# Adaptive-normalised block: retention, gated linear attention, convolutional gated feed-forward, final norm

A Trainium2 kernel in Tile, and a series of changes to it. Each change is traced through the code, then its result is given.

The kernel handles 1024 prompt tokens and 64 sample tokens as three column chunks of widths 384, 384 and 320. Rows are normalised and transposed into high and low F32R pairs in `actp`, and `mm3` forms the products of split weights with three TensorE matmuls per block of 128 rows. `wload` and `wsplit` rotate weights through three slots each of `raw`, `hi` and `lo` in `wp`, while `headp`, then `attn` with `glap` or `retp`, then `ffn` take turns in the remaining SBUF. Recurrent states pass from block to block through `sbd` and `rstate`, and the eight PSUM banks are divided among four pools. Dependencies recorded on tiles and slot releases order the engines and the DMAs; no explicit semaphore is written.

## The inputs

The reference program's inputs, by name, type and shape:

~~~text
x_prompt: float32 [1, 1024, 1024]
x_sample: float32 [1, 64, 1024]
c_prompt: float32 [1, 1024]
c_sample: float32 [1, 1024]
state_ret: float32 [1, 1, 4, 128, 128]
state_gla: float32 [1, 1, 4, 64, 128]
cache_ffn_conv: float32 [1, 1, 2, 2816]
w_ada: float32 [1, 1024, 6144]
b_ada: float32 [1, 6144]
g_norm_mix: float32 [1, 1024]
w_in: float32 [1, 1024, 3600]
w_a2: float32 [1, 16, 256]
b_a2: float32 [1, 256]
g_ret_norm: float32 [1, 512]
g_gla_norm: float32 [1, 512]
w_out: float32 [1, 1024, 1024]
g_norm_ffn: float32 [1, 1024]
w_ffn_in: float32 [1, 1024, 5632]
conv_w: float32 [1, 3, 2816]
conv_b: float32 [1, 2816]
w_ffn_out: float32 [1, 2816, 1024]
g_final: float32 [1024]
~~~

## The kernel

This version passes the check below.

~~~python
from contextlib import ExitStack
import numpy as np
import concourse.bass as bass
import concourse.tile as tile
from concourse import mybir
from concourse.masks import make_identity
from concourse._compat import with_exitstack
F32 = mybir.dt.float32
F32R = mybir.dt.float32r
I32 = mybir.dt.int32
AF = mybir.ActivationFunctionType
ALU = mybir.AluOpType
PSUM = bass.MemoryType.PSUM
P = 128
D = 1024
KD = D // P
SEQ = 1024
SMP = 64
CW = 384
NC3 = 3
WID = (384, 384, 320)
FF = 2816
NF = FF // P
EPS = 1e-6
RH = 4
DK = 128
GTAU = 16.0
PAST = 512
ROPE_BASE = 10000.0
LEVELS = (64, 32, 16, 8, 4, 2, 1)
FGROUPS = (2,) * 11
C_RQ, C_RK, C_RV, C_RG, C_GQ, C_GK, C_GV, C_GR, C_GA = (
    0, 512, 1024, 1536, 2048, 2304, 2560, 3072, 3584)
LOG_G = [float(np.log1p(-(2.0 ** (-5.0 - h)))) for h in range(RH)]
@with_exitstack
def stream_step_kernel(
    ctx, tc,
    x_prompt, x_sample, c_prompt, c_sample, state_ret, state_gla, cache_ffn_conv,
    w_ada, b_ada, g_norm_mix, w_in, w_a2, b_a2, g_ret_norm, g_gla_norm, w_out,
    g_norm_ffn, w_ffn_in, conv_w, conv_b, w_ffn_out, g_final,
    t_cos, t_sin, t_dec, t_xi, t_zeta, t_mask,
    y_prompt, y_sample, o_ret_p, o_gla_p, o_cache_p, o_ret_s, o_gla_s, o_cache_s,
):
    nc = tc.nc
    V, S, G, T = nc.vector, nc.scalar, nc.gpsimd, nc.tensor
    const = ctx.enter_context(tc.tile_pool(name="const", bufs=1))
    wp = ctx.enter_context(tc.tile_pool(name="wp", bufs=3))
    actp = ctx.enter_context(tc.tile_pool(name="actp", bufs=48))
    small = ctx.enter_context(tc.tile_pool(name="small", bufs=4))
    mxg = ctx.enter_context(tc.tile_pool(name="mxg", bufs=12))
    ps_mm = ctx.enter_context(tc.tile_pool(name="ps_mm", bufs=3, space=PSUM))
    ps_sc = ctx.enter_context(tc.tile_pool(name="ps_sc", bufs=2, space=PSUM))
    ps_o = ctx.enter_context(tc.tile_pool(name="ps_o", bufs=2, space=PSUM))
    ps_st = ctx.enter_context(tc.tile_pool(name="ps_st", bufs=1, space=PSUM))
    def bank(pool=ps_mm, tag="mm"):
        return pool.tile([P, 512], F32, tag=tag, name=tag)
    ident = const.tile([P, P], F32, name="ident")
    make_identity(nc, ident)
    ones = const.tile([P, 1], F32, name="ones")
    G.memset(ones, 1.0)
    zeros = const.tile([P, 64], F32, name="zeros")
    G.memset(zeros, 0.0)
    def rows(ap):
        return ap.rearrange("(k p) -> k p", p=P)
    def wload(src, nk, ncol):
        raw = wp.tile([P, nk, ncol], F32, tag="raw", name="raw", bufs=3)
        nc.sync.dma_start(out=raw, in_=src.rearrange("(k p) c -> p k c", p=P))
        return raw
    def wsplit(raw, nk, ncol):
        hi = wp.tile([P, nk, ncol], F32R, tag="hi", name="hi", bufs=3)
        lo = wp.tile([P, nk, ncol], F32R, tag="lo", name="lo", bufs=3)
        S.copy(out=hi, in_=raw)
        V.tensor_tensor(out=lo, in0=raw, in1=hi.bitcast(F32), op=ALU.subtract)
        return hi, lo
    def weights(src, nk, ncol):
        return wsplit(wload(src, nk, ncol), nk, ncol)
    def mm3(out, trip):
        n = len(trip)
        for i, (sh, sl, mh, ml) in enumerate(trip):
            T.matmul(out, sh, mh, start=(i == 0), stop=False)
            T.matmul(out, sh, ml, start=False, stop=False)
            T.matmul(out, sl, mh, start=False, stop=(i == n - 1))
    def act_pair():
        return (actp.tile([P, CW], F32R, tag="act", name="act_hi"),
                actp.tile([P, CW], F32R, tag="act", name="act_lo"))
    def rsqrt(v, n, tag):
        ii = small.tile([P, n], I32, tag=tag + "i", name=tag + "i", bufs=2)
        V.tensor_scalar(out=ii, in0=v.bitcast(I32), scalar1=1, scalar2=None,
                        op0=ALU.logical_shift_right)
        jj = small.tile([P, n], I32, tag=tag + "j", name=tag + "j", bufs=2)
        V.tensor_scalar(out=jj, in0=ii, scalar1=-1, scalar2=0x5F3759DF,
                        op0=ALU.mult, op1=ALU.add)
        r = jj.bitcast(F32)
        for it in range(3):
            a = small.tile([P, n], F32, tag=f"{tag}a", name=tag + "a", bufs=2)
            V.scalar_tensor_tensor(out=a, in0=v, scalar=-0.5, in1=r, op0=ALU.mult, op1=ALU.mult)
            V.tensor_tensor(out=a, in0=a, in1=r, op=ALU.mult)
            r2 = small.tile([P, n], F32, tag=f"{tag}r", name=tag + "r", bufs=3)
            V.scalar_tensor_tensor(out=r2, in0=a, scalar=1.5, in1=r, op0=ALU.add, op1=ALU.mult)
            r = r2
        return r
    NV1 = 92
    v1r = const.tile([NV1, P], F32, name="v1r")
    off = {}
    at = 0
    for name, src, n in (("cp", c_prompt[0], 8), ("cs", c_sample[0], 8), ("bada", b_ada[0], 48),
                         ("gmix", g_norm_mix[0], 8), ("gret", g_ret_norm[0], 4),
                         ("ggla", g_gla_norm[0], 4), ("gffn", g_norm_ffn[0], 8),
                         ("ba2", b_a2[0], 2)):
        nc.scalar.dma_start(out=v1r[at:at + n, :], in_=rows(src))
        off[name] = at
        at += n
    NV1 = at
    v1 = const.tile([P, NV1], F32, name="v1")
    pv = bank(ps_st, "st")
    T.transpose(out=pv[:, 0:NV1], in_=v1r[0:NV1, :], identity=ident[0:NV1, 0:NV1])
    V.tensor_copy(out=v1, in_=pv[:, 0:NV1])
    def vec(name, i=0, n=1):
        return v1[:, off[name] + i:off[name] + i + n]
    csil = const.tile([P, KD, 2], F32, name="csil")
    S.activation(out=csil.rearrange("p k j -> p j k"),
                 in_=v1[:, off["cp"]:off["cp"] + 16].rearrange("p (j k) -> p j k", j=2),
                 func=AF.Silu)
    A1 = const.tile([P, KD, 2], F32, name="A1")
    B1 = const.tile([P, KD, 2], F32, name="B1")
    A2 = const.tile([P, KD, 2], F32, name="A2")
    B2 = const.tile([P, KD, 2], F32, name="B2")
    G1 = const.tile([P, KD, 2], F32, name="G1")
    G2 = const.tile([P, KD, 2], F32, name="G2")
    bp1 = const.tile([P, 48], F32, name="bp1")
    V.tensor_scalar(out=bp1, in0=vec("bada", 0, 48), scalar1=1.0, scalar2=None, op0=ALU.add)
    def mod_write(dst, k, which, psum):
        col = which * 8 + k
        if which in (1, 4):
            g = vec("gmix" if which == 1 else "gffn", k)
            V.tensor_scalar(out=dst[:, k, :], in0=psum, scalar1=bp1[:, col:col + 1], scalar2=g,
                            op0=ALU.add, op1=ALU.mult)
        else:
            V.tensor_scalar(out=dst[:, k, :], in0=psum, scalar1=vec("bada", col), scalar2=None,
                            op0=ALU.add)
    def load_x(c, k2):
        xt = wp.tile([P, 3, 256], F32, tag="raw", name="xt", bufs=3)
        cs = slice(k2 * 256, (k2 + 1) * 256)
        nb = 3 if c < 2 else 2
        nc.sync.dma_start(out=xt[:, 0:nb, :], in_=x_prompt[0, c * CW:c * CW + nb * P, cs]
                          .rearrange("(j p) d -> p j d", p=P))
        if c == 2:
            G.memset(xt[SMP:P, 2, :], 0.0)
            nc.sync.dma_start(out=xt[0:SMP, 2, :], in_=x_sample[0, :, cs])
        return xt
    attn_ctx = ExitStack()
    headp = attn_ctx.enter_context(tc.tile_pool(name="headp", bufs=1, reuse_waits="tile"))
    attn = None
    xs = {}
    def load_chunk(c):
        for t in range(c * 3, c * 3 + 3):
            xt = headp.tile([P, D], F32, tag="xs", name="xs", bufs=9)
            if t < 8:
                nc.sync.dma_start(out=xt, in_=x_prompt[0, t * P:(t + 1) * P, :])
            else:
                G.memset(xt[SMP:P, :], 0.0)
                nc.sync.dma_start(out=xt[0:SMP, :], in_=x_sample[0])
            xs[t] = xt
    def norm_chunk(c):
        ssq = small.tile([P, 3], F32, tag="ssq", name="ssq", bufs=3)
        for j in range(3):
            junk = wp.tile([P, D], F32, tag="lo", name="junk", bufs=3)
            S.activation(out=junk, in_=xs[c * 3 + j], func=AF.Square, accum_out=ssq[:, j:j + 1])
        vv = small.tile([P, 3], F32, tag="vv", name="vv", bufs=3)
        V.tensor_scalar(out=vv, in0=ssq, scalar1=1.0 / D, scalar2=EPS, op0=ALU.mult, op1=ALU.add)
        rstd = rsqrt(vv, 3, "n")
        for j in range(3):
            V.tensor_scalar(out=xs[c * 3 + j], in0=xs[c * 3 + j], scalar1=rstd[:, j:j + 1],
                            scalar2=None, op0=ALU.mult)
    def ada_load(which, q):
        c0 = which * D + q * 256
        out = []
        for k4 in range(2):
            wa = headp.tile([P, 4, 256], F32, tag="wa", name="wa", bufs=6)
            nc.sync.dma_start(out=wa, in_=w_ada[0, k4 * 512:(k4 + 1) * 512, c0:c0 + 256]
                              .rearrange("(k p) c -> p k c", p=P))
            out.append(wa)
        return out
    def mod_pe(which, dst, q):
        wa = ada_load(which, q)
        pm = bank(ps_st, "st")
        for i in range(2):
            for kk in range(KD):
                T.matmul(pm[:, 2 * i:2 * i + 2], wa[kk // 4][:, kk % 4, i * P:(i + 1) * P],
                         csil[:, kk, :], start=(kk == 0), stop=(kk == KD - 1))
        for i in range(2):
            mod_write(dst, q * 2 + i, which, pm[:, 2 * i:2 * i + 2])
    def mod_dve(which, dst, q, quick):
        wa = ada_load(which, q)
        accs = [headp.tile([P, 256], F32, tag=f"acc{j}", name=f"acc{j}", bufs=2)
                for j in range(2)]
        for kk in range(KD):
            for j in range(2):
                w = wa[kk // 4][:, kk % 4, :]
                if kk == 0:
                    V.tensor_scalar(out=accs[j], in0=w, scalar1=csil[:, kk, j:j + 1],
                                    scalar2=None, op0=ALU.mult)
                else:
                    V.scalar_tensor_tensor(out=accs[j], in0=w, scalar=csil[:, kk, j:j + 1],
                                           in1=accs[j], op0=ALU.mult, op1=ALU.add)
        pm = bank(ps_st, "st")
        if quick:
            for i in range(2):
                for j in range(2):
                    T.matmul(pm[:, 2 * i + j:2 * i + j + 1], accs[j][:, i * P:(i + 1) * P], ones,
                             start=True, stop=True)
            src = pm
        else:
            for i in range(2):
                for j in range(2):
                    n = 2 * i + j
                    T.transpose(out=pm[:, n * P:(n + 1) * P], in_=accs[j][:, i * P:(i + 1) * P],
                                identity=ident)
            src = small.tile([P, 4], F32, tag="msum", name="msum", bufs=2)
            V.tensor_reduce(out=src, in_=pm.rearrange("p (n q) -> p n q", q=P),
                            axis=mybir.AxisListType.X, op=ALU.add)
        for i in range(2):
            mod_write(dst, q * 2 + i, which, src[:, 2 * i:2 * i + 2])
    h = [[None] * KD for _ in range(NC3)]
    def make_h(c, k):
        pt = bank(ps_sc, "sc")
        for j in range(3):
            T.transpose(out=pt[:, j * P:(j + 1) * P], in_=xs[c * 3 + j][:, k * P:(k + 1) * P],
                        identity=ident)
        hf = headp.tile([P, CW], F32, tag="hf", name="hf", bufs=3)
        for lo_, hi_, j in (((0, CW, 0),) if c < 2 else ((0, 256, 0), (256, CW, 1))):
            V.tensor_scalar(out=hf[:, lo_:hi_], in0=pt[:, lo_:hi_], scalar1=A1[:, k, j:j + 1],
                            scalar2=B1[:, k, j:j + 1], op0=ALU.mult, op1=ALU.add)
        hh, hl = act_pair()
        S.copy(out=hh, in_=hf)
        G.tensor_tensor(out=hl, in0=hf, in1=hh.bitcast(F32), op=ALU.subtract)
        h[c][k] = (hh, hl)
    load_chunk(0)
    norm_chunk(0)
    for q in range(4):
        mod_dve(1, A1, q, True)
        mod_pe(0, B1, q)
        if q in (1, 2):
            load_chunk(q)
            norm_chunk(q)
        for k in (2 * q, 2 * q + 1):
            make_h(0, k)
    for c in (1, 2):
        for k in range(KD):
            make_h(c, k)
    def win(c0, ncol=P, k0=0, nk=KD):
        return weights(w_in[0, k0 * P:(k0 + nk) * P, c0:c0 + ncol], nk, ncol)
    def proj(c0, evac, src=None, acts=None):
        hi, lo = win(c0) if src is None else src
        for c in range(NC3):
            ps = bank()
            w = WID[c]
            a = (acts or h)[c]
            mm3(ps[:, 0:w], [(hi[:, k, :], lo[:, k, :], a[k][0][:, 0:w], a[k][1][:, 0:w])
                             for k in range(KD)])
            evac(c, w, ps)
    mix = [[None] * KD for _ in range(NC3)]
    def gate_evac(m):
        def f(c, w, ps):
            mt = mxg.tile([P, CW], F32, tag="mx", name="mix", bufs=12)
            S.activation(out=mt[:, 0:w], in_=ps[:, 0:w], func=AF.Silu)
            mix[c][m] = mt
        return f
    def late_gate(m):
        def f(c, w, ps):
            gt = attn.tile([P, CW], F32, tag="t1", name="gate", bufs=3)
            S.activation(out=gt[:, 0:w], in_=ps[:, 0:w], func=AF.Silu)
            mt = mix[c][m]
            V.tensor_tensor(out=mt[:, 0:w], in0=mt[:, 0:w], in1=gt[:, 0:w], op=ALU.mult)
        return f
    for m in range(4):
        proj(C_GR + m * P, gate_evac(4 + m))
    for which, dst in ((2, G1), (4, A2), (3, B2), (5, G2)):
        for q in range(4):
            mod_dve(which, dst, q, False)
    attn_ctx.close()
    attn_ctx = ExitStack()
    attn = attn_ctx.enter_context(tc.tile_pool(name="attn", bufs=3, reuse_waits="tile"))
    gla_ctx = ExitStack()
    glap = gla_ctx.enter_context(tc.tile_pool(name="glap", bufs=3, reuse_waits="tile"))
    tmask = glap.tile([P, 128 + 64 * len(LEVELS)], I32, name="tmask", bufs=1)
    wa2 = glap.tile([32, 256], F32, name="wa2", bufs=1)
    nc.scalar.dma_start(out=tmask, in_=t_mask)
    for r in range(2):
        nc.scalar.dma_start(out=wa2[16 * r:16 * r + 16, :], in_=w_a2[0])
    qbd = []
    for i in range(3):
        z = glap.tile([P, 3, 2, 64], F32, name=f"qbd{i}", bufs=1)
        G.memset(z, 0.0)
        qbd.append(z)
    sbd = []
    for i in range(3):
        z = glap.tile([P, 2, P], F32, name=f"sbd{i}", bufs=1)
        G.memset(z, 0.0)
        sbd.append(z)
    rga = wp.tile([P, KD, 16], F32, tag="rga", name="rga", bufs=1)
    nc.sync.dma_start(out=rga, in_=w_in[0, :, C_GA:C_GA + 16].rearrange("(k p) c -> p k c", p=P))
    wga = wp.tile([P, KD, 32], F32R, tag="wga", name="wga", bufs=1)
    wgb = wp.tile([P, KD, 32], F32R, tag="wgb", name="wgb", bufs=1)
    S.copy(out=wga[:, :, 0:16], in_=rga)
    V.tensor_tensor(out=wga[:, :, 16:32], in0=rga, in1=wga[:, :, 0:16].bitcast(F32),
                    op=ALU.subtract)
    S.copy(out=wgb[:, :, 0:16], in_=rga)
    S.copy(out=wgb[:, :, 16:32], in_=zeros[:, 0:1, None].broadcast_to([P, KD, 16]))
    ga = []
    for c in range(NC3):
        w = WID[c]
        ps = bank()
        for k in range(KD):
            T.matmul(ps[0:32, 0:w], wga[:, k, :], h[c][k][0][:, 0:w], start=(k == 0), stop=False)
            T.matmul(ps[0:32, 0:w], wgb[:, k, :], h[c][k][1][:, 0:w], start=False,
                     stop=(k == KD - 1))
        gt = glap.tile([32, CW], F32, tag="ga", name="ga", bufs=3)
        S.copy(out=gt[:, 0:w], in_=ps[0:32, 0:w])
        ga.append(gt)
    def vproj(c0):
        u = [win(c0, 256, 0, 4), win(c0, 256, 4, 4)]
        vt = []
        for c in range(NC3):
            v = attn.tile([P, 3, 256], F32, tag="v", name="v", bufs=3)
            for j in range(3):
                ps = bank()
                trip = []
                for k in range(KD):
                    hi, lo = u[k // 4]
                    a = h[c][k]
                    sl = slice(j * P, (j + 1) * P)
                    trip.append((a[0][:, sl], a[1][:, sl], hi[:, k % 4, :], lo[:, k % 4, :]))
                mm3(ps[:, 0:256], trip)
                S.copy(out=v[:, j, :], in_=ps[:, 0:256])
            vt.append(v)
        return vt
    def ragged(tag, pool=None):
        t = (pool or attn).tile([P, CW], F32, tag=tag, name=tag, bufs=3)
        return t
    def gla_pair(p):
        bt = []
        for c in range(NC3):
            w = WID[c]
            px = bank(ps_sc, "sc")
            T.matmul(px[:, 0:w], wa2[:, p * P:(p + 1) * P], ga[c][:, 0:w], start=True, stop=True)
            e = attn.tile([P, CW], F32, tag="t1", name="e", bufs=3)
            mn = attn.tile([P, CW], F32, tag="t2", name="mn", bufs=3)
            S.activation(out=e[:, 0:w], in_=px[:, 0:w], func=AF.Abs, bias=vec("ba2", p))
            V.tensor_scalar(out=mn[:, 0:w], in0=px[:, 0:w], scalar1=vec("ba2", p), scalar2=0.0,
                            op0=ALU.add, op1=ALU.min)
            S.activation(out=e[:, 0:w], in_=e[:, 0:w], func=AF.Exp, scale=-1.0)
            S.activation(out=e[:, 0:w], in_=e[:, 0:w], func=AF.Ln, bias=1.0)
            if w < CW:
                G.memset(mn[:, w:CW], 0.0)
            G.tensor_tensor(out=mn[:, 0:w], in0=mn[:, 0:w], in1=e[:, 0:w], op=ALU.subtract)
            b = glap.tile([P, CW], F32, tag="b", name="b", bufs=3)
            for j in range(3):
                sl = slice(j * P, (j + 1) * P)
                V.tensor_tensor_scan(out=b[:, sl], data0=ones.broadcast_to([P, P]),
                                     data1=mn[:, sl], initial=0.0, op0=ALU.mult, op1=ALU.add)
            bt.append(b)
        qt, kt = [], []
        def ev(lst, tag, scale):
            def f(c, w, ps):
                t = attn.tile([P, CW], F32, tag=tag, name=tag, bufs=3)
                if w < CW:
                    G.memset(t[:, w:CW], 0.0)
                if scale is None:
                    V.tensor_copy(out=t[:, 0:w], in_=ps[:, 0:w])
                else:
                    V.tensor_scalar(out=t[:, 0:w], in0=ps[:, 0:w], scalar1=scale, scalar2=None,
                                    op0=ALU.mult)
                lst.append(t)
            return f
        proj(C_GQ + p * P, ev(qt, "q", 0.125))
        proj(C_GK + p * P, ev(kt, "k", None))
        vt = vproj(C_GV + p * 256)
        sst = None
        for c in range(NC3):
            q, k, b, v = qt[c], kt[c], bt[c], vt[c]
            b3 = b.rearrange("p (j t) -> p j t", t=P)
            att = glap.tile([P, 3, 2, P], F32, tag="att", name="att", bufs=1)
            G.memset(att, 0.0)
            for hd in range(2):
                r = slice(hd * 64, hd * 64 + 64)
                pd = bank(ps_sc, "sc")
                for j in range(3):
                    T.matmul(pd[:, j * P:(j + 1) * P], k[r, j * P:(j + 1) * P],
                             q[r, j * P:(j + 1) * P], start=True, stop=True)
                V.copy_predicated(
                    out=att[:, :, hd, :],
                    mask=tmask[:, 0:P][:, None, :].broadcast_to([P, 3, P]),
                    data=pd[:, 0:CW].rearrange("p (j t) -> p j t", t=P))
            for li, cc in enumerate(LEVELS):
                nb = CW // (2 * cc)
                bv = b.rearrange("p (n t) -> p n t", t=2 * cc)
                dd = attn.tile([P, CW], F32, tag="t1", name="dd", bufs=3)
                dv = dd.rearrange("p (n t) -> p n t", t=2 * cc)
                G.tensor_tensor(out=dv, in0=bv,
                                in1=bv[:, :, cc - 1:cc].broadcast_to([P, nb, 2 * cc]),
                                op=ALU.subtract)
                S.activation(out=dv[:, :, 0:cc], in_=dv[:, :, 0:cc], func=AF.Exp,
                             scale=-1.0 / GTAU)
                S.activation(out=dv[:, :, cc:2 * cc], in_=dv[:, :, cc:2 * cc], func=AF.Exp,
                             scale=1.0 / GTAU)
                kk = attn.tile([P, CW], F32, tag="t2", name="kk", bufs=3)
                V.tensor_tensor(out=kk, in0=k, in1=dd, op=ALU.mult)
                z = qbd[li % 3]
                qv = q.rearrange("p (j n two t) -> p j n two t", j=3, two=2, t=cc)
                d5 = dd.rearrange("p (j n two t) -> p j n two t", j=3, two=2, t=cc)
                for hd in range(2):
                    r = slice(hd * 64, hd * 64 + 64)
                    zo = z[r, :, hd, :].rearrange("p j (n t) -> p j n t", t=cc)
                    V.tensor_tensor(out=zo, in0=qv[r, :, :, 1, :], in1=d5[r, :, :, 1, :],
                                    op=ALU.mult)
                pl = bank(ps_sc, "sc")
                for j in range(3):
                    T.matmul(pl[:, j * P:(j + 1) * P], kk[:, j * P:(j + 1) * P],
                             z[:, j, :, :], start=True, stop=True)
                ao = att.rearrange("p j h (n two t) -> p (j h) n two t", two=2, t=cc)
                mo = 128 + 64 * li
                V.copy_predicated(
                    out=ao[:, :, :, 1, :],
                    mask=tmask[:, mo:mo + 64].rearrange("p (n t) -> p n t", t=cc)[:, None, :, :]
                    .broadcast_to([P, 6, 64 // cc, cc]),
                    data=pl[:, 0:CW].rearrange("p (g n t) -> p g n t", g=6, t=cc))
            qe = attn.tile([P, CW], F32, tag="qe", name="qe", bufs=2)
            S.activation(out=qe, in_=b, func=AF.Exp, scale=1.0 / GTAU)
            G.tensor_tensor(out=qe, in0=qe, in1=q, op=ALU.mult)
            eL = small.tile([P, 3], F32, tag="eL", name="eL", bufs=2)
            S.activation(out=eL, in_=b3[:, :, P - 1], func=AF.Exp, scale=1.0 / GTAU)
            kh = attn.tile([P, CW], F32, tag="t1", name="kh", bufs=3)
            kh3 = kh.rearrange("p (j t) -> p j t", t=P)
            G.tensor_tensor(out=kh3, in0=b3, in1=b3[:, :, P - 1:P].broadcast_to([P, 3, P]),
                            op=ALU.subtract)
            S.activation(out=kh, in_=kh, func=AF.Exp, scale=-1.0 / GTAU)
            V.tensor_tensor(out=kh, in0=kh, in1=k, op=ALU.mult)
            pk = bank(ps_sc, "sc")
            for j in range(3):
                T.transpose(out=pk[:, j * P:(j + 1) * P], in_=kh[:, j * P:(j + 1) * P],
                            identity=ident)
            khT = attn.tile([P, CW], F32, tag="kT", name="khT", bufs=2)
            V.tensor_copy(out=khT, in_=pk[:, 0:CW])
            on = attn.tile([P, 3, 2, P], F32, tag="on", name="on", bufs=1)
            st = small.tile([P, 6, 6], F32, tag="bst", name="bst", bufs=2)
            mv = small.tile([P, 6, 2], F32, tag="bmv", name="bmv", bufs=2)
            for j in range(3):
                gi = c * 3 + j
                if gi == 8:
                    sst = sbd[2]
                    for hd in range(2):
                        nc.sync.dma_start(out=sst[hd * 64:hd * 64 + 64, hd, :],
                                          in_=state_gla[0, 0, 2 * p + hd])
                po = bank(ps_o, "o")
                if sst is not None:
                    T.matmul(po[:, 0:256], qe[:, j * P:(j + 1) * P], sst, start=True, stop=False)
                for hd in range(2):
                    T.matmul(po[:, hd * P:(hd + 1) * P], att[:, j, hd, :],
                             v[:, j, hd * P:(hd + 1) * P], start=(sst is None),
                             stop=(sst is None or hd == 1))
                S.copy(out=on[:, j, :, :], in_=po[:, 0:256])
                for hd in range(2):
                    V.bn_stats(out=st[:, 2 * j + hd, :], in_=on[:, j, hd, :])
                    V.bn_aggr(out=mv[:, 2 * j + hd, :], in_=st[:, 2 * j + hd, :])
                pst = bank(ps_st, "st")
                T.matmul(pst[:, 0:256], khT[:, j * P:(j + 1) * P], v[:, j, :], start=True,
                         stop=True)
                ns = sbd[gi % 2]
                for hd in range(2):
                    r = slice(hd * 64, hd * 64 + 64)
                    if sst is None:
                        V.tensor_copy(out=ns[r, hd, :], in_=pst[r, hd * P:(hd + 1) * P])
                    else:
                        V.scalar_tensor_tensor(out=ns[r, hd, :], in0=sst[r, hd, :], scalar=eL[r, j:j + 1],
                                               in1=pst[r, hd * P:(hd + 1) * P], op0=ALU.mult,
                                               op1=ALU.add)
                sst = ns
                if gi >= 7:
                    dst = o_gla_p if gi == 7 else o_gla_s
                    for hd in range(2):
                        nc.sync.dma_start(out=dst[0, 0, 2 * p + hd],
                                          in_=ns[hd * 64:hd * 64 + 64, hd, :])
            ms = small.tile([P, 6], F32, tag="ms", name="ms", bufs=2)
            V.tensor_tensor(out=ms, in0=mv[:, :, 0], in1=mv[:, :, 0], op=ALU.mult)
            V.scalar_tensor_tensor(out=ms, in0=ms, scalar=EPS, in1=mv[:, :, 1], op0=ALU.add,
                                   op1=ALU.add)
            rs = rsqrt(ms, 6, "g")
            for j in range(3):
                for hd in range(2):
                    i = 2 * j + hd
                    V.tensor_scalar(out=on[:, j, hd, :], in0=on[:, j, hd, :],
                                    scalar1=rs[:, i:i + 1], scalar2=None, op0=ALU.mult)
            w = WID[c]
            for hd in range(2):
                pt = bank(ps_sc, "sc")
                for j in range(3):
                    T.transpose(out=pt[:, j * P:(j + 1) * P], in_=on[:, j, hd, :], identity=ident)
                mt = mix[c][4 + 2 * p + hd]
                V.scalar_tensor_tensor(out=mt[:, 0:w], in0=pt[:, 0:w],
                                       scalar=vec("ggla", 2 * p + hd), in1=mt[:, 0:w],
                                       op0=ALU.mult, op1=ALU.mult)
    def ret_head(hd, vt, vo):
        qt, kt = [], []
        def ev(lst, tag):
            def f(c, w, ps):
                s0 = c * CW
                t1 = attn.tile([P, CW], F32, tag="t1", name="t1", bufs=3)
                t2 = attn.tile([P, CW], F32, tag="t2", name="t2", bufs=3)
                V.tensor_tensor(out=t1[:, 0:w], in0=ps[:, 0:w], in1=tcos[:, s0:s0 + w],
                                op=ALU.mult)
                V.tensor_tensor(out=t2[0:64, 0:w], in0=ps[64:128, 0:w],
                                in1=tsin[64:128, s0:s0 + w], op=ALU.mult)
                V.tensor_tensor(out=t2[64:128, 0:w], in0=ps[0:64, 0:w],
                                in1=tsin[0:64, s0:s0 + w], op=ALU.mult)
                t = attn.tile([P, CW], F32, tag=tag, name=tag, bufs=3)
                if w < CW:
                    G.memset(t[:, w:CW], 0.0)
                G.tensor_tensor(out=t[:, 0:w], in0=t1[:, 0:w], in1=t2[:, 0:w], op=ALU.add)
                lst.append(t)
            return f
        proj(C_RQ + hd * P, ev(qt, "q"))
        proj(C_RK + hd * P, ev(kt, "k"))
        g = LOG_G[hd]
        sst = None
        for c in range(NC3):
            q, k, v = qt[c], kt[c], vt[c]
            psc = bank(ps_sc, "sc")
            for j in range(3):
                sl = slice(j * P, (j + 1) * P)
                T.matmul(psc[:, sl], k[:, sl], q[:, sl], start=True, stop=True)
            att = attn.tile([P, 3, P], F32, tag="qs", name="ratt", bufs=2)
            V.tensor_tensor(out=att, in0=psc[:, 0:CW].rearrange("p (j t) -> p j t", t=P),
                            in1=tdec[:, hd, None, :].broadcast_to([P, 3, P]), op=ALU.mult)
            qx = attn.tile([P, 3, P], F32, tag="qe", name="qx", bufs=2)
            G.tensor_tensor(out=qx, in0=q.rearrange("p (j t) -> p j t", t=P),
                            in1=txi[:, hd, None, :].broadcast_to([P, 3, P]), op=ALU.mult)
            pk = bank(ps_sc, "sc")
            for j in range(3):
                sl = slice(j * P, (j + 1) * P)
                T.transpose(out=pk[:, sl], in_=k[:, sl], identity=ident)
            kz = attn.tile([P, CW], F32, tag="kT", name="kz", bufs=2)
            if c < 2:
                S.activation(out=kz, in_=pk[:, 0:CW], func=AF.Copy, scale=tzeta[:, hd:hd + 1])
            else:
                S.activation(out=kz[:, 0:256], in_=pk[:, 0:256], func=AF.Copy,
                             scale=tzeta[:, hd:hd + 1])
                S.activation(out=kz[:, 256:CW], in_=pk[:, 256:CW], func=AF.Copy,
                             scale=tzeta[:, RH + hd:RH + hd + 1])
            on = attn.tile([P, 3, P], F32, tag="on", name="ron", bufs=1)
            st = small.tile([P, 3, 6], F32, tag="bst", name="bst", bufs=2)
            mv = small.tile([P, 3, 2], F32, tag="bmv", name="bmv", bufs=2)
            po = bank(ps_o, "o")
            for j in range(3):
                gi = c * 3 + j
                sl = slice(j * P, (j + 1) * P)
                if gi == 8:
                    sst = small.tile([P, P], F32, tag="state", name="rstate", bufs=4)
                    nc.sync.dma_start(out=sst, in_=state_ret[0, 0, hd])
                T.matmul(po[:, sl], att[:, j, :], v[:, j, vo:vo + P], start=True,
                         stop=(sst is None))
                if sst is not None:
                    T.matmul(po[:, sl], qx[:, j, :], sst, start=False, stop=True)
                S.copy(out=on[:, j, :], in_=po[:, sl])
                V.bn_stats(out=st[:, j, :], in_=on[:, j, :])
                V.bn_aggr(out=mv[:, j, :], in_=st[:, j, :])
                pst = bank(ps_st, "st")
                T.matmul(pst[:, 0:P], kz[:, sl], v[:, j, vo:vo + P], start=True, stop=True)
                ns = small.tile([P, P], F32, tag="state", name="rstate", bufs=4)
                if sst is None:
                    V.tensor_copy(out=ns, in_=pst[:, 0:P])
                else:
                    gl = float(np.exp(g * (P if gi < 8 else SMP)))
                    V.scalar_tensor_tensor(out=ns, in0=sst, scalar=gl, in1=pst[:, 0:P],
                                           op0=ALU.mult, op1=ALU.add)
                sst = ns
                if gi >= 7:
                    nc.sync.dma_start(out=(o_ret_p if gi == 7 else o_ret_s)[0, 0, hd], in_=ns)
            ve = small.tile([P, 3], F32, tag="ve", name="ve", bufs=2)
            V.tensor_scalar(out=ve, in0=mv[:, :, 1], scalar1=EPS, scalar2=None, op0=ALU.add)
            rs = rsqrt(ve, 3, "r")
            for j in range(3):
                V.tensor_scalar(out=on[:, j, :], in0=on[:, j, :],
                                scalar1=mv[:, j, 0:1], scalar2=rs[:, j:j + 1], op0=ALU.subtract,
                                op1=ALU.mult)
            pt = bank(ps_sc, "sc")
            for j in range(3):
                T.transpose(out=pt[:, j * P:(j + 1) * P], in_=on[:, j, :], identity=ident)
            w = WID[c]
            mt = retp.tile([P, CW], F32, tag="mx", name="mix", bufs=12)
            S.activation(out=mt[:, 0:w], in_=pt[:, 0:w], func=AF.Copy, scale=vec("gret", hd))
            mix[c][hd] = mt
    for p in range(2):
        gla_pair(p)
    gla_ctx.close()
    retp = attn_ctx.enter_context(tc.tile_pool(name="retp", bufs=1, reuse_waits="tile"))
    tcos = retp.tile([P, SEQ + SMP], F32, name="tcos")
    tsin = retp.tile([P, SEQ + SMP], F32, name="tsin")
    tdec = retp.tile([P, RH, P], F32, name="tdec")
    txi = retp.tile([P, RH, P], F32, name="txi")
    tzeta = retp.tile([P, 2 * RH], F32, name="tzeta")
    nc.sync.dma_start(out=tcos, in_=t_cos)
    nc.sync.dma_start(out=tsin, in_=t_sin)
    nc.sync.dma_start(out=tdec, in_=t_dec)
    nc.sync.dma_start(out=txi, in_=t_xi[None, :, :].broadcast_to([P, RH, P]))
    nc.sync.dma_start(out=tzeta, in_=t_zeta)
    for hp in range(2):
        vt = vproj(C_RV + hp * 256)
        for i in range(2):
            ret_head(2 * hp + i, vt, i * P)
    for hd in range(RH):
        proj(C_RG + hd * P, late_gate(hd))
    mxs = [[None] * KD for _ in range(NC3)]
    for c in range(NC3):
        w = WID[c]
        for k in range(KD):
            mh, ml = act_pair()
            S.copy(out=mh[:, 0:w], in_=mix[c][k][:, 0:w])
            G.tensor_tensor(out=ml[:, 0:w], in0=mix[c][k][:, 0:w], in1=mh[:, 0:w].bitcast(F32),
                            op=ALU.subtract)
            mxs[c][k] = (mh, ml)
    attn_ctx.close()
    ffn = ctx.enter_context(tc.tile_pool(name="ffn", bufs=2, reuse_waits="tile"))
    cwr = ffn.tile([88, P], F32, name="cwr", bufs=1)
    nc.scalar.dma_start(out=cwr[0:66, :], in_=conv_w[0].rearrange("j (f p) -> (j f) p", p=P))
    nc.scalar.dma_start(out=cwr[66:88, :], in_=rows(conv_b[0]))
    chr_ = ffn.tile([44, P], F32, name="chr", bufs=1)
    nc.scalar.dma_start(out=chr_, in_=cache_ffn_conv[0, 0].rearrange("j (f p) -> (j f) p", p=P))
    cw = ffn.tile([P, 88], F32, name="cw", bufs=1)
    ch = ffn.tile([P, 44], F32, name="ch", bufs=1)
    pv = bank(ps_st, "st")
    T.transpose(out=pv[:, 0:88], in_=cwr, identity=ident[0:88, 0:88])
    T.transpose(out=pv[:, 88:132], in_=chr_, identity=ident[0:44, 0:44])
    V.tensor_copy(out=cw, in_=pv[:, 0:88])
    V.tensor_copy(out=ch, in_=pv[:, 88:132])
    tails = ffn.tile([P, 2, 2, NF], F32, name="tails", bufs=1)
    x2 = [[None] * KD for _ in range(NC3)]
    h2 = [[None] * KD for _ in range(NC3)]
    wo = [weights(w_out[0, :, m * P:(m + 1) * P], KD, P) for m in range(0)]
    def parts(c):
        return ((0, WID[c], 0),) if c < 2 else ((0, 256, 0), (256, 320, 1))
    for c in range(NC3):
        w = WID[c]
        for k in range(KD):
            if k % 2 == 0:
                xr = load_x(c, k // 2)
            pt = bank(ps_sc, "sc")
            for j in range(3):
                T.transpose(out=pt[:, j * P:(j + 1) * P], in_=xr[:, j, (k % 2) * P:(k % 2 + 1) * P],
                            identity=ident)
            xt = (mxg if k < 4 else ffn).tile([P, CW], F32, tag="mx", name="x2", bufs=12)
            S.copy(out=xt[:, 0:w], in_=pt[:, 0:w])
            x2[c][k] = xt
        sqs = ffn.tile([P, CW], F32, tag="sqs", name="sqs", bufs=2)
        for m in range(KD):
            hi, lo = weights(w_out[0, :, m * P:(m + 1) * P], KD, P)
            ps = bank()
            mm3(ps[:, 0:w], [(hi[:, k, :], lo[:, k, :], mxs[c][k][0][:, 0:w],
                              mxs[c][k][1][:, 0:w]) for k in range(KD)])
            xt = x2[c][m]
            for a, b, j in parts(c):
                V.scalar_tensor_tensor(out=xt[:, a:b], in0=ps[:, a:b], scalar=G1[:, m, j:j + 1],
                                       in1=xt[:, a:b], op0=ALU.mult, op1=ALU.add)
            if m == 0:
                S.activation(out=sqs[:, 0:w], in_=xt[:, 0:w], func=AF.Square)
            else:
                sq = ffn.tile([P, CW], F32, tag="yf", name="sq", bufs=2)
                S.activation(out=sq[:, 0:w], in_=xt[:, 0:w], func=AF.Square)
                G.tensor_tensor(out=sqs[:, 0:w], in0=sqs[:, 0:w], in1=sq[:, 0:w], op=ALU.add)
        pn = bank(ps_st, "st")
        vv = small.tile([P, 3], F32, tag="vv", name="vv", bufs=3)
        if w < CW:
            G.memset(sqs[:, w:CW], 0.0)
        for j in range(3):
            T.matmul(pn[:, j:j + 1], sqs[:, j * P:(j + 1) * P], ones, start=True, stop=True)
        V.tensor_scalar(out=vv, in0=pn[:, 0:3], scalar1=1.0 / D, scalar2=EPS, op0=ALU.mult,
                        op1=ALU.add)
        rstd = rsqrt(vv, 3, "n")
        pb = bank(ps_o, "o")
        for j in range(3):
            T.matmul(pb[:, j * P:(j + 1) * P], rstd[:, j:j + 1].broadcast_to([P, P]), ident,
                     start=True, stop=True)
        for k in range(KD):
            tt = ffn.tile([P, CW], F32, tag="cv", name="tt", bufs=2)
            hh, hl = act_pair()
            for a, b, j in parts(c):
                V.scalar_tensor_tensor(out=tt[:, a:b], in0=x2[c][k][:, a:b],
                                       scalar=A2[:, k, j:j + 1], in1=pb[:, a:b], op0=ALU.mult,
                                       op1=ALU.mult)
                S.activation(out=hh[:, a:b], in_=tt[:, a:b], func=AF.Identity,
                             bias=B2[:, k, j:j + 1])
                V.scalar_tensor_tensor(out=hl[:, a:b], in0=tt[:, a:b], scalar=B2[:, k, j:j + 1],
                                       in1=hh[:, a:b].bitcast(F32), op0=ALU.add, op1=ALU.subtract)
            h2[c][k] = (hh, hl)
    AB = SEQ + SMP + 4
    SS = SEQ + 2
    def cwv(j, f):
        return cw[:, j * NF + f:j * NF + f + 1]
    def ffn_tile(f):
        ab = ffn.tile([P, AB], F32, tag="ab", name="ab", bufs=2)
        G.memset(ab[:, 0:2], 0.0)
        G.tensor_copy(out=ab[:, SS:SS + 2],
                      in_=ch.rearrange("p (j f) -> p j f", j=2)[:, :, f])
        def eva(c, w, ps):
            if c < 2:
                S.copy(out=ab[:, 2 + c * CW:2 + c * CW + w], in_=ps[:, 0:w])
            else:
                S.copy(out=ab[:, 2 + 768:2 + SEQ], in_=ps[:, 0:256])
                S.copy(out=ab[:, SS + 2:SS + 2 + SMP], in_=ps[:, 256:320])
        proj(f * P, eva, src=weights(w_ffn_in[0, :, f * P:(f + 1) * P], KD, P), acts=h2)
        cv = ffn.tile([P, AB], F32, tag="cv", name="cv", bufs=2)
        n = AB - 2
        V.tensor_scalar(out=cv[:, 0:n], in0=ab[:, 0:n], scalar1=cwv(0, f),
                        scalar2=cw[:, 66 + f:67 + f], op0=ALU.mult, op1=ALU.add)
        V.scalar_tensor_tensor(out=cv[:, 0:n], in0=ab[:, 1:n + 1], scalar=cwv(1, f),
                               in1=cv[:, 0:n], op0=ALU.mult, op1=ALU.add)
        V.scalar_tensor_tensor(out=cv[:, 0:n], in0=ab[:, 2:n + 2], scalar=cwv(2, f),
                               in1=cv[:, 0:n], op0=ALU.mult, op1=ALU.add)
        G.tensor_copy(out=tails[:, 0, :, f], in_=ab[:, SEQ:SEQ + 2])
        G.tensor_copy(out=tails[:, 1, :, f], in_=ab[:, AB - 2:AB])
        S.activation(out=cv[:, 0:n], in_=cv[:, 0:n], func=AF.Silu)
        ys = []
        def evu(c, w, ps):
            yf = ffn.tile([P, CW], F32, tag="yf", name="yf", bufs=2)
            s0 = c * CW
            V.tensor_tensor(out=yf[:, 0:min(w, 384 if c < 2 else 256)],
                            in0=ps[:, 0:min(w, 384 if c < 2 else 256)],
                            in1=cv[:, s0:s0 + (384 if c < 2 else 256)], op=ALU.mult)
            if c == 2:
                V.tensor_tensor(out=yf[:, 256:320], in0=ps[:, 256:320], in1=cv[:, SS:SS + SMP],
                                op=ALU.mult)
            yh = ffn.tile([P, CW], F32R, tag="y", name="yh", bufs=18)
            yl = ffn.tile([P, CW], F32R, tag="y", name="yl", bufs=18)
            S.copy(out=yh[:, 0:w], in_=yf[:, 0:w])
            G.tensor_tensor(out=yl[:, 0:w], in0=yf[:, 0:w], in1=yh[:, 0:w].bitcast(F32),
                            op=ALU.subtract)
            ys.append((yh, yl))
        proj(FF + f * P, evu, src=weights(w_ffn_in[0, :, FF + f * P:FF + (f + 1) * P], KD, P),
             acts=h2)
        return ys
    def ffn_out(f0, yts, last):
        ws = [wsplit(wload(w_ffn_out[0, (f0 + i) * P:(f0 + i + 1) * P, :], 1, D), 1, D)
              for i in range(len(yts))]
        for c in range(NC3):
            w = WID[c]
            for m in range(KD):
                ms = slice(m * P, (m + 1) * P)
                ps = bank()
                mm3(ps[:, 0:w], [(hi[:, 0, ms], lo[:, 0, ms], yts[i][c][0][:, 0:w],
                                  yts[i][c][1][:, 0:w]) for i, (hi, lo) in enumerate(ws)])
                for a, b, j in parts(c):
                    V.scalar_tensor_tensor(out=x2[c][m][:, a:b], in0=ps[:, a:b],
                                           scalar=G2[:, m, j:j + 1], in1=x2[c][m][:, a:b],
                                           op0=ALU.mult, op1=ALU.add)
    pend = None
    f = 0
    for gi, g in enumerate(FGROUPS):
        f0 = f
        yts = []
        for i in range(g):
            yts.append(ffn_tile(f))
            f += 1
            if i == 0 and pend is not None:
                ffn_out(*pend, False)
                pend = None
        pend = (f0, yts)
    ffn_out(*pend, True)
    for s, dst in ((0, o_cache_p), (1, o_cache_s)):
        pc = bank(ps_st, "st")
        T.transpose(out=pc[0:2 * NF, 0:P], in_=tails[:, s, :, :].rearrange("p j f -> p (j f)"),
                    identity=ident)
        cs = small.tile([2 * NF, P], F32, tag="cs", name="cs", bufs=2)
        V.tensor_copy(out=cs, in_=pc[0:2 * NF, 0:P])
        nc.sync.dma_start(out=dst[0, 0].rearrange("j (f p) -> (j f) p", p=P), in_=cs)
    gfin = wp.tile([P, D], F32, tag="hi", name="gfin", bufs=3)
    nc.scalar.dma_start(out=gfin, in_=g_final[None, :].broadcast_to([P, D]))
    for t in range(9):
        c, j = divmod(t, 3)
        n = P if t < 8 else SMP
        ss = small.tile([P, 2], F32, tag="fss", name="fss", bufs=2)
        halves = []
        for hf in range(2):
            pt = bank(ps_sc, "sc") if hf == 0 else bank(ps_mm, "mm")
            for k in range(4):
                T.transpose(out=pt[0:n, k * P:(k + 1) * P],
                            in_=x2[c][hf * 4 + k][:, j * P:j * P + n], identity=ident)
            junk = wp.tile([P, 512], F32, tag="lo", name="junk", bufs=3)
            S.activation(out=junk[0:n], in_=pt[0:n], func=AF.Square, accum_out=ss[0:n, hf:hf + 1])
            halves.append(pt)
        vv = small.tile([P, 1], F32, tag="fvv", name="fvv", bufs=2)
        V.tensor_tensor(out=vv[0:n], in0=ss[0:n, 0:1], in1=ss[0:n, 1:2], op=ALU.add)
        if n < P:
            G.memset(vv[n:P], 1.0)
        V.tensor_scalar(out=vv, in0=vv, scalar1=1.0 / D, scalar2=EPS, op0=ALU.mult, op1=ALU.add)
        rstd = rsqrt(vv, 1, "f")
        yt = wp.tile([P, D], F32, tag="raw", name="yt", bufs=3)
        for hf in range(2):
            V.scalar_tensor_tensor(out=yt[0:n, hf * 512:(hf + 1) * 512], in0=halves[hf][0:n],
                                   scalar=rstd[0:n, 0:1], in1=gfin[0:n, hf * 512:(hf + 1) * 512],
                                   op0=ALU.mult, op1=ALU.mult)
        if t < 8:
            nc.sync.dma_start(out=y_prompt[0, t * P:(t + 1) * P, :], in_=yt)
        else:
            nc.sync.dma_start(out=y_sample[0], in_=yt[0:SMP, :])
def _tables():
    f = np.float32
    inv = (ROPE_BASE ** (-np.arange(0, DK, 2) / DK)).astype(f)
    pos = np.concatenate([np.arange(SEQ), PAST + np.arange(SMP)]).astype(f)
    ang = (pos[:, None] * inv[None, :]).astype(f)
    cos, sin = np.cos(ang).T, np.sin(ang).T
    t_cos = np.concatenate([cos, cos], 0).astype(f)
    t_sin = np.concatenate([sin, -sin], 0).astype(f)
    g = np.array(LOG_G)
    i = np.arange(P)
    d = i[None, :] - i[:, None]
    dec = np.where(d[:, None, :] >= 0, np.exp(g[None, :, None] * np.maximum(d, 0)[:, None, :]), 0.0)
    sc = DK ** -0.5
    xi = np.exp(g[:, None] * (i + 1.0)[None, :])
    zp = np.exp(g[None, :] * (P - 1.0 - i)[:, None]) * sc
    zs = np.where(i[:, None] < SMP, np.exp(g[None, :] * np.maximum(SMP - 1.0 - i, 0)[:, None]), 0.0) * sc
    masks = [i[:, None] == i[None, :]]
    for c in LEVELS:
        j = np.arange(64)
        t = (j // c) * 2 * c + c + j % c
        masks.append((i[:, None] // (2 * c) == t[None, :] // (2 * c)) & (i[:, None] % (2 * c) < c))
    return {
        "t_cos": np.ascontiguousarray(t_cos), "t_sin": np.ascontiguousarray(t_sin),
        "t_dec": (dec * sc).astype(f), "t_xi": xi.astype(f),
        "t_zeta": np.concatenate([zp, zs], 1).astype(f),
        "t_mask": np.concatenate(masks, 1).astype(np.int32),
    }
_INS = ["x_prompt", "x_sample", "c_prompt", "c_sample", "state_ret", "state_gla",
        "cache_ffn_conv", "w_ada", "b_ada", "g_norm_mix", "w_in", "w_a2", "b_a2", "g_ret_norm",
        "g_gla_norm", "w_out", "g_norm_ffn", "w_ffn_in", "conv_w", "conv_b", "w_ffn_out", "g_final"]
_TAB = ["t_cos", "t_sin", "t_dec", "t_xi", "t_zeta", "t_mask"]
_OUTS = [(1, 1024, 1024), (1, 64, 1024), (1, 1, 4, 128, 128), (1, 1, 4, 64, 128), (1, 1, 2, 2816),
         (1, 1, 4, 128, 128), (1, 1, 4, 64, 128), (1, 1, 2, 2816)]
def kernel(**inputs):
    import concourse.bacc as bacc
    from concourse.bass_utils import run_bass_kernel_spmd
    nc = bacc.Bacc("TRN2", target_bir_lowering=False, num_devices=1)
    tabs = _tables()
    arrays, args = {}, []
    for name in _INS + _TAB:
        a = np.ascontiguousarray(inputs[name] if name in _INS else tabs[name])
        arrays[f"in_{name}_dram"] = a
        args.append(nc.dram_tensor(f"in_{name}_dram", a.shape, mybir.dt.from_np(a.dtype),
                                   kind="ExternalInput").ap())
    for i, shape in enumerate(_OUTS):
        args.append(nc.dram_tensor(f"out_{i}_dram", shape, F32, kind="ExternalOutput").ap())
    with tile.TileContext(nc) as tc:
        stream_step_kernel(tc, *args)
    r = run_bass_kernel_spmd(nc, [arrays], core_ids=[0])
    return tuple(r.results[0][f"out_{i}_dram"] for i in range(len(_OUTS)))
~~~

## The check

Each version is built for the chip and then run in the instruction-level simulator with its race detector on. The run must end, and the outputs must be finite and agree with the reference within bounds. A version can fail by a data race (a PSUM bank conflict among them), a semaphore race, a deadlock, NaN or inf, wrong values, a read of memory that it has not written, or a refusal by the build. The simulator fills memory that was never written with NaN and refuses most reads of bytes that still belong to an earlier tile. Tile gives a tile its slot at its first write; tiles of one tag take their slots in the order in which the code first writes them, while other ready work may be reordered; a deadlock over slots is found when the kernel is built.

## Change 1, to the kernel above

~~~diff
--- before.py
+++ after.py
@@ -298,10 +298,10 @@
         z = glap.tile([P, 2, P], F32, name=f"sbd{i}", bufs=1)
         G.memset(z, 0.0)
         sbd.append(z)
-    rga = wp.tile([P, KD, 16], F32, tag="rga", name="rga", bufs=1)
+    rga = glap.tile([P, KD, 16], F32, tag="rga", name="rga", bufs=1)
     nc.sync.dma_start(out=rga, in_=w_in[0, :, C_GA:C_GA + 16].rearrange("(k p) c -> p k c", p=P))
-    wga = wp.tile([P, KD, 32], F32R, tag="wga", name="wga", bufs=1)
-    wgb = wp.tile([P, KD, 32], F32R, tag="wgb", name="wgb", bufs=1)
+    wga = glap.tile([P, KD, 32], F32R, tag="wga", name="wga", bufs=1)
+    wgb = glap.tile([P, KD, 32], F32R, tag="wgb", name="wgb", bufs=1)
     S.copy(out=wga[:, :, 0:16], in_=rga)
     V.tensor_tensor(out=wga[:, :, 16:32], in0=rga, in1=wga[:, :, 0:16].bitcast(F32),
                     op=ALU.subtract)
~~~

The change allocates `rga`, `wga` and `wgb` from `glap` rather than `wp`, keeping their shapes, tags and single buffers. Two things are to be checked: whether `glap` with these three tiles fits in SBUF beside the other open pools, and whether every matmul that reads `wga` and `wgb` is ordered before `retp` reuses the bytes that `gla_ctx.close()` releases.

`glap` holds `tmask` (2304 bytes per partition), `wa2` (1024), three `qbd` (1536 each), three `sbd` (1024 each), three `ga` and three `b` of 1.5 KiB, and a 3 KiB `att`: 22.75 KiB. `rga` adds 512 bytes, `wga` and `wgb` 1 KiB each, giving 25.25 KiB. `attn` takes 39 KiB. Below them stand `const` 2.3, `wp` now 36, `actp` 72, `small` 5.1 and `mxg` 18 KiB. The sum is 197.7 KiB, under the 208 KiB that the Trainium skill (SBUF) leaves usable; `headp` is already closed.

Each of the three tags is requested once with `bufs=1`, so no slot rotates. The `ga` loop runs 3 chunks by 8 values of `k`, so 24 matmuls read `wga` and 24 read `wgb`.

A tile's release depends on every instruction that accessed it, here including 24 matmuls for `wga` and 24 for `wgb`. `retp` is opened with `reuse_waits="tile"`, so the DMA loads of `tcos`, `tsin` and the other tables wait for the releases of the tiles that held those bytes. No load lands under a pending read.

Verdict: it passes the check.

Result: the version passed the check.

## Change 2, to the kernel above

~~~diff
--- before.py
+++ after.py
@@ -164,7 +164,7 @@
     def norm_chunk(c):
         ssq = small.tile([P, 3], F32, tag="ssq", name="ssq", bufs=3)
         for j in range(3):
-            junk = wp.tile([P, D], F32, tag="lo", name="junk", bufs=3)
+            junk = headp.tile([P, D], F32, tag="wal", name="junk", bufs=2)
             S.activation(out=junk, in_=xs[c * 3 + j], func=AF.Square, accum_out=ssq[:, j:j + 1])
         vv = small.tile([P, 3], F32, tag="vv", name="vv", bufs=3)
         V.tensor_scalar(out=vv, in0=ssq, scalar1=1.0 / D, scalar2=EPS, op0=ALU.mult, op1=ALU.add)
~~~

The change takes `junk` in `norm_chunk` from `headp` under the new tag `wal` with two buffers, where it came from `wp` under tag `lo` with three. Two things are to be checked: whether `headp` with two more 4 KiB buffers per partition fits in SBUF beside `const`, `wp`, `actp`, `small` and `mxg`, and whether three `junk` writes per chunk rotate safely through two slots.

`headp` already holds nine `xs` tiles of 4 KiB per partition (36 KiB), six `wa` of 4 KiB (24), two each of `acc0` and `acc1` at 1 KiB (4) and three `hf` of 1.5 KiB (4.5): 68.5 KiB. `junk` is `[P, D]` in F32, 4 KiB, and `bufs=2` makes it 8, so the pool needs 76.5 KiB. `wp` gives nothing back, because `wsplit` still asks for three 4 KiB slots of tag `lo`.

Five pools opened on `ctx` lie underneath until the kernel ends: `const` 2.3 KiB, `wp` 38.5, `actp` 72, `small` 5.1 and `mxg` 18, together 135.9. Adding 76.5 gives 212.4 KiB. The Trainium skill (SBUF) puts the usable space at about 208 KiB per partition, so `headp` is more than 4 KiB too large.

The rotation itself is sound. Each `junk` has one writer, `S.activation`, and no reader, since only `accum_out` is used; the third of a chunk waits for the first to finish. That does not help a pool that cannot be placed.

Verdict: the build refuses it.

Result: the version was refused by the build.

~~~text
ValueError: Not enough space for pool "headp" with 76.5 kb per partition, max_allocated=0 in MemoryType.SB. There was 71.9375 kb per partition left
  Pool allocated at kernel.py:152
  line 852, in kernel: stream_step_kernel(tc, *args)
~~~

## Change 3, to the kernel above

~~~diff
--- before.py
+++ after.py
@@ -561,8 +561,7 @@
                          stop=(sst is None))
                 if sst is not None:
                     T.matmul(po[:, sl], qx[:, j, :], sst, start=False, stop=True)
-                S.copy(out=on[:, j, :], in_=po[:, sl])
-                V.bn_stats(out=st[:, j, :], in_=on[:, j, :])
+                V.bn_stats(out=st[:, j, :], in_=po[:, sl])
                 V.bn_aggr(out=mv[:, j, :], in_=st[:, j, :])
                 pst = bank(ps_st, "st")
                 T.matmul(pst[:, 0:P], kz[:, sl], v[:, j, vo:vo + P], start=True, stop=True)
@@ -580,7 +579,7 @@
             V.tensor_scalar(out=ve, in0=mv[:, :, 1], scalar1=EPS, scalar2=None, op0=ALU.add)
             rs = rsqrt(ve, 3, "r")
             for j in range(3):
-                V.tensor_scalar(out=on[:, j, :], in0=on[:, j, :],
+                V.tensor_scalar(out=on[:, j, :], in0=po[:, j * P:(j + 1) * P],
                                 scalar1=mv[:, j, 0:1], scalar2=rs[:, j:j + 1], op0=ALU.subtract,
                                 op1=ALU.mult)
             pt = bank(ps_sc, "sc")
~~~

The change drops the copy of `po` into `on` in `ret_head`, so `bn_stats` and the normalising `tensor_scalar` read `po` in PSUM directly. Two things are to be checked: whether each finished third of `po` keeps its values when a later `start=True` matmul writes the same bank, and whether `po` keeps its `ps_o` slot until the last `tensor_scalar` has read it.

`po` comes from `bank`, `[P, 512]` in F32, which is 2 KiB and one PSUM bank; third `j` occupies columns `j*P` to `j*P+127`. Each third is finished by one matmul, or two when `sst` exists, before the next third's `start=True` is issued. That start clears written-bits over the bank, but the Trainium skill (PSUM) states that data stay, and the matmul writes only its own 128 columns. Nothing accumulates into a finished third afterwards.

`bn_stats` and `tensor_scalar` each take one PSUM input, with `mv` and `rs` in SBUF. Accesses by two engines to one bank are serialised by bank-level dependencies, so the read of third `j` and the write of third `j+1` do not collide.

`ps_o` has two slots and `po` is requested once per chunk, so `c = 2` reuses the slot of `c = 0`. Its release depends on all accessors, now including three `tensor_scalar` calls. Those need `rs`, derived through `ve` and `mv` from the same chunk, so no circle forms. They also fill all of `on` before the transposes read it.

Verdict: it passes the check.

Result: the version passed the check.

## Change 4, on top of change 1

This one passes the check and is taken as given; later changes start from it.

~~~diff
--- before.py
+++ after.py
@@ -121,6 +121,15 @@
     S.activation(out=csil.rearrange("p k j -> p j k"),
                  in_=v1[:, off["cp"]:off["cp"] + 16].rearrange("p (j k) -> p j k", j=2),
                  func=AF.Silu)
+    csa = const.tile([P, KD, 4], F32R, name="csa")
+    csb = const.tile([P, KD, 4], F32R, name="csb")
+    V.tensor_copy(out=csa[:, :, 0:2], in_=csil)
+    V.tensor_tensor(out=csa[:, :, 2:4], in0=csil, in1=csa[:, :, 0:2].bitcast(F32),
+                    op=ALU.subtract)
+    V.tensor_copy(out=csb[:, :, 0:2], in_=csil)
+    V.tensor_copy(out=csb[:, :, 2:4], in_=zeros[:, 0:16].rearrange("p (k j) -> p k j", j=2))
+    sel = const.tile([4, 2], F32, name="sel")
+    V.tensor_tensor(out=sel, in0=ident[0:4, 0:2], in1=ident[0:4, 2:4], op=ALU.add)
     A1 = const.tile([P, KD, 2], F32, name="A1")
     B1 = const.tile([P, KD, 2], F32, name="B1")
     A2 = const.tile([P, KD, 2], F32, name="A2")
~~~

## Change 5, on top of change 4

~~~diff
--- before.py
+++ after.py
@@ -181,55 +181,58 @@
         for j in range(3):
             V.tensor_scalar(out=xs[c * 3 + j], in0=xs[c * 3 + j], scalar1=rstd[:, j:j + 1],
                             scalar2=None, op0=ALU.mult)
-    def ada_load(which, q):
+    def mod_quick(which, dst, q):
         c0 = which * D + q * 256
-        out = []
+        pr = bank(ps_st, "st")
         for k4 in range(2):
-            wa = headp.tile([P, 4, 256], F32, tag="wa", name="wa", bufs=6)
+            wa = headp.tile([P, 4, 256], F32, tag="wa", name="wa", bufs=3)
             nc.sync.dma_start(out=wa, in_=w_ada[0, k4 * 512:(k4 + 1) * 512, c0:c0 + 256]
                               .rearrange("(k p) c -> p k c", p=P))
-            out.append(wa)
-        return out
-    def mod_pe(which, dst, q):
-        wa = ada_load(which, q)
+            wh = headp.tile([P, 4, 256], F32R, tag="wah", name="wah", bufs=2)
+            wl = headp.tile([P, 4, 256], F32R, tag="wal", name="wal", bufs=2)
+            S.copy(out=wh, in_=wa)
+            V.tensor_tensor(out=wl, in0=wa, in1=wh.bitcast(F32), op=ALU.subtract)
+            for k in range(4):
+                kk = k4 * 4 + k
+                T.matmul(pr[0:4, 0:256], csa[:, kk, :], wh[:, k, :], start=(kk == 0), stop=False)
+                T.matmul(pr[0:4, 0:256], csb[:, kk, :], wl[:, k, :], start=False,
+                         stop=(kk == KD - 1))
+        rw = headp.tile([4, 256], F32, tag="rw", name="rw", bufs=2)
+        S.copy(out=rw, in_=pr[0:4, 0:256])
         pm = bank(ps_st, "st")
         for i in range(2):
-            for kk in range(KD):
-                T.matmul(pm[:, 2 * i:2 * i + 2], wa[kk // 4][:, kk % 4, i * P:(i + 1) * P],
-                         csil[:, kk, :], start=(kk == 0), stop=(kk == KD - 1))
+            T.matmul(pm[:, 2 * i:2 * i + 2], rw[:, i * P:(i + 1) * P], sel, start=True, stop=True)
         for i in range(2):
             mod_write(dst, q * 2 + i, which, pm[:, 2 * i:2 * i + 2])
-    def mod_dve(which, dst, q, quick):
-        wa = ada_load(which, q)
-        accs = [headp.tile([P, 256], F32, tag=f"acc{j}", name=f"acc{j}", bufs=2)
+    def mod_piece(which, dst, q, pool):
+        accs = [pool.tile([P, 512], F32, tag=f"acc{j}", name=f"acc{j}", bufs=1)
                 for j in range(2)]
-        for kk in range(KD):
-            for j in range(2):
-                w = wa[kk // 4][:, kk % 4, :]
-                if kk == 0:
-                    V.tensor_scalar(out=accs[j], in0=w, scalar1=csil[:, kk, j:j + 1],
-                                    scalar2=None, op0=ALU.mult)
-                else:
-                    V.scalar_tensor_tensor(out=accs[j], in0=w, scalar=csil[:, kk, j:j + 1],
-                                           in1=accs[j], op0=ALU.mult, op1=ALU.add)
-        pm = bank(ps_st, "st")
-        if quick:
-            for i in range(2):
+        for k2 in range(4):
+            c0 = which * D + q * 512
+            raw = wload(w_ada[0, k2 * 256:(k2 + 1) * 256, c0:c0 + 512], 2, 512)
+            for k in range(2):
+                kk = k2 * 2 + k
                 for j in range(2):
-                    T.matmul(pm[:, 2 * i + j:2 * i + j + 1], accs[j][:, i * P:(i + 1) * P], ones,
-                             start=True, stop=True)
-            src = pm
-        else:
-            for i in range(2):
-                for j in range(2):
-                    n = 2 * i + j
-                    T.transpose(out=pm[:, n * P:(n + 1) * P], in_=accs[j][:, i * P:(i + 1) * P],
-                                identity=ident)
-            src = small.tile([P, 4], F32, tag="msum", name="msum", bufs=2)
-            V.tensor_reduce(out=src, in_=pm.rearrange("p (n q) -> p n q", q=P),
+                    if kk == 0:
+                        V.tensor_scalar(out=accs[j], in0=raw[:, k, :],
+                                        scalar1=csil[:, kk, j:j + 1], scalar2=None,
+                                        op0=ALU.mult)
+                    else:
+                        V.scalar_tensor_tensor(out=accs[j], in0=raw[:, k, :],
+                                               scalar=csil[:, kk, j:j + 1], in1=accs[j],
+                                               op0=ALU.mult, op1=ALU.add)
+        sums = small.tile([P, 4, 2], F32, tag="msum", name="msum", bufs=2)
+        for j in range(2):
+            pm = bank(ps_st, "st")
+            for i in range(4):
+                T.transpose(out=pm[:, i * P:(i + 1) * P], in_=accs[j][:, i * P:(i + 1) * P],
+                            identity=ident)
+            V.tensor_reduce(out=sums[:, :, j], in_=pm.rearrange("p (n q) -> p n q", q=P),
                             axis=mybir.AxisListType.X, op=ALU.add)
-        for i in range(2):
-            mod_write(dst, q * 2 + i, which, src[:, 2 * i:2 * i + 2])
+        for i in range(4):
+            mod_write(dst, q * 4 + i, which, sums[:, i, :])
+    pieces = [(which, dst, q) for which, dst in ((2, G1), (4, A2), (3, B2), (5, G2))
+              for q in range(2)]
     h = [[None] * KD for _ in range(NC3)]
     def make_h(c, k):
         pt = bank(ps_sc, "sc")
@@ -246,9 +249,12 @@
         h[c][k] = (hh, hl)
     load_chunk(0)
     norm_chunk(0)
+    first = {}
     for q in range(4):
-        mod_dve(1, A1, q, True)
-        mod_pe(0, B1, q)
+        mod_quick(1, A1, q)
+        mod_quick(0, B1, q)
+        if q < 3:
+            first[q] = weights(w_in[0, :, C_GR + q * P:C_GR + (q + 1) * P], KD, P)
         if q in (1, 2):
             load_chunk(q)
             norm_chunk(q)
@@ -283,10 +289,7 @@
             V.tensor_tensor(out=mt[:, 0:w], in0=mt[:, 0:w], in1=gt[:, 0:w], op=ALU.mult)
         return f
     for m in range(4):
-        proj(C_GR + m * P, gate_evac(4 + m))
-    for which, dst in ((2, G1), (4, A2), (3, B2), (5, G2)):
-        for q in range(4):
-            mod_dve(which, dst, q, False)
+        proj(C_GR + m * P, gate_evac(4 + m), src=first.get(m))
     attn_ctx.close()
     attn_ctx = ExitStack()
     attn = attn_ctx.enter_context(tc.tile_pool(name="attn", bufs=3, reuse_waits="tile"))
@@ -383,8 +386,10 @@
                 lst.append(t)
             return f
         proj(C_GQ + p * P, ev(qt, "q", 0.125))
+        mod_piece(*pieces.pop(0), attn)
         proj(C_GK + p * P, ev(kt, "k", None))
         vt = vproj(C_GV + p * 256)
+        mod_piece(*pieces.pop(0), attn)
         sst = None
         for c in range(NC3):
             q, k, b, v = qt[c], kt[c], bt[c], vt[c]
@@ -529,6 +534,7 @@
                 lst.append(t)
             return f
         proj(C_RQ + hd * P, ev(qt, "q"))
+        mod_piece(*pieces.pop(0), attn)
         proj(C_RK + hd * P, ev(kt, "k"))
         g = LOG_G[hd]
         sst = None
~~~

The change computes `A1` and `B1` with split matmuls, spreads the other modulation vectors over the attention phase as `mod_piece` calls, and loads three gate weights early into `first`. Two things are to be checked: whether `junk` in `norm_chunk` can obtain its `lo` slots while `first` holds weights there, and whether all eight `pieces` are written before `G1`, `A2`, `B2` and `G2` are read.

Tag `lo` of `wp` has three slots. `first[0]` takes one at `q = 0`, `first[1]` one at `q = 1`, and the three `junk` tiles of `norm_chunk(1)` pass through the remaining slot. At `q = 2`, `first[2]` takes that last slot before `norm_chunk(2)` is called, and first writes within a tag follow code order. The first `junk` of `norm_chunk(2)` finds 3 of 3 slots held.

A `first` slot is released only after `proj(C_GR + m * P, gate_evac(4 + m), src=first.get(m))` has run its matmuls for all three chunks. Chunk 2 reads `h[2][k]`, made by `make_h(2, k)` from `xs[6]` to `xs[8]`. Those tiles need `rstd` from `ssq`, which is the `accum_out` of the activation that writes `junk`. So `junk` waits for `lo`, `lo` for the chunk-2 matmuls, and those for `junk`. The `wsplit` for `m = 3` likewise queues behind the three `hi` tiles of `first`.

The modulation count is right: two pops in each of two `gla_pair` calls and one in each of four `ret_head` calls give eight, all before `ffn` opens. Execution never gets there.

Verdict: it deadlocks.

Result: the version deadlocked.

~~~text
DeadlockException: Deadlock detected!
Tile junk_481 (needed by I-482, InstActivation from kernel.py::177) is waiting for a slot of tag 'lo' of pool 'wp' (bufs=3); all of that tag's slots are held by lo_237, lo_335, lo_470.
Tile hi_1036 (needed by I-1038, InstTensorCopy from kernel.py::72) is waiting for a slot of tag 'hi' (without tag= or offset=, a tile's tag is its name) of pool 'wp' (bufs=3); all of that tag's slots are held by hi_236, hi_334, hi_469.
Tile raw_1346 (needed by I-1347, InstDMACopy from kernel.py::67) is waiting for a slot of tag 'raw' (without tag= or offset=, a tile's tag is its name) of pool 'wp' (bufs=3); all of that tag's slots are held by raw_1034, raw_1250, raw_1340.
If the tiles on a line above must be live at the same time, raise bufs= for their tag or give some of them another tag.
[cut]
~~~

## Change 6, on top of change 4

~~~diff
--- before.py
+++ after.py
@@ -307,10 +307,10 @@
         z = glap.tile([P, 2, P], F32, name=f"sbd{i}", bufs=1)
         G.memset(z, 0.0)
         sbd.append(z)
-    rga = glap.tile([P, KD, 16], F32, tag="rga", name="rga", bufs=1)
+    rga = wp.tile([P, KD, 16], F32, tag="rga", name="rga", bufs=1)
     nc.sync.dma_start(out=rga, in_=w_in[0, :, C_GA:C_GA + 16].rearrange("(k p) c -> p k c", p=P))
-    wga = glap.tile([P, KD, 32], F32R, tag="wga", name="wga", bufs=1)
-    wgb = glap.tile([P, KD, 32], F32R, tag="wgb", name="wgb", bufs=1)
+    wga = wp.tile([P, KD, 32], F32R, tag="wga", name="wga", bufs=1)
+    wgb = wp.tile([P, KD, 32], F32R, tag="wgb", name="wgb", bufs=1)
     S.copy(out=wga[:, :, 0:16], in_=rga)
     V.tensor_tensor(out=wga[:, :, 16:32], in0=rga, in1=wga[:, :, 0:16].bitcast(F32),
                     op=ALU.subtract)
~~~

The change allocates `rga`, `wga` and `wgb` from `wp` rather than `glap`, with the same shapes, tags and single buffers. Two things are to be checked: whether `wp` with these tiles and `const` with `csa`, `csb` and `sel` fit in SBUF together while `headp` is open, and whether `wga` and `wgb` are fully written before the `ga` matmuls read them.

`wp` holds three 4 KiB slots each of `raw`, `hi` and `lo`, 36 KiB, and gains `rga` at 512 bytes and `wga` and `wgb` at 1 KiB each: 38.5 KiB. `const` with `csa`, `csb` and `sel` is 2.6 KiB; `actp` is 72, `small` 5.1 and `mxg` 18. Together they take 136.2 KiB. `headp` needs 68.5, reaching 204.7 of the usable 208. Of the later occupants, `attn` with `retp` needs 69.5 and `ffn` 70, so the peak is 206.2 KiB.

`wga[:, :, 0:16]` is written by `S.copy` from `rga`, and `wga[:, :, 16:32]` by `V.tensor_tensor`. Both halves of `wgb` are written by `S.copy`, one from `rga` and one from `zeros` broadcast to `[P, KD, 16]`. That covers all 32 columns for each of the 8 values of `k`.

Each `ga` matmul reads `wga[:, k, :]` or `wgb[:, k, :]`, so the recorded dependencies make it wait for both writers of its tile, and the copies from `rga` wait for the `rga` DMA. Each tag is requested once and `wp` stays open to the end, so no other tile takes these bytes.

Verdict: it passes the check.

Result: the version passed the check.
